# A change to a kernel

A Trainium2 kernel in raw Bass. Each change is traced through the code before it is run; then its result is given, and at the end why.

## The inputs

From the reference program:

~~~python
D_MODEL = 1024
BATCH = 1
SEQ = 512
DEPTH = 2
DEC_BATCH = 8
DEC_SEQ = 4
PAST_LEN = 1024
PAGE_SIZE = 128
N_AB_LAYERS = (DEPTH + 1) // 2
N_C_LAYERS = DEPTH // 2
N_HEADS_A = 8
HEAD_DIM_A = 64
ATTN_W = N_HEADS_A * HEAD_DIM_A
MOBA_BLOCK = 256
MOBA_TOPK = 3
Q_CHUNK = 32
CONV_CH = D_MODEL // 2
CONV_W = 3
IN_AB = 3 * ATTN_W + 3 * CONV_CH
CHUNK_C = 128
N_GROUPS_C = 8
C_WIDTH = D_MODEL
C_GROUP = C_WIDTH // N_GROUPS_C
D_FF = 4 * D_MODEL
EPS = 1e-6
kernel_name = "moba_shortconv_gmlp_hybrid_step"
_drawn_inputs = setup_inputs
def setup_inputs(seed: int = 0) -> dict:
    key = jax.random.key(seed)
    ks = jax.random.split(key, 24)
    n_pages = PAST_LEN // PAGE_SIZE
    n_used = DEC_BATCH * n_pages
    n_pool = n_used + n_used // 4
    page_table = jax.random.permutation(ks[0], n_pool)[:n_used].reshape(DEC_BATCH, n_pages).astype(jnp.int32)
    def nrm(k, shape, scale=1.0):
        return jax.random.normal(k, shape, jnp.float32) * scale
    return {
        "x_prompt": nrm(ks[1], (BATCH, SEQ, D_MODEL)),
        "x_sample": nrm(ks[2], (DEC_BATCH, DEC_SEQ, D_MODEL)),
        "cache_k": nrm(ks[3], (N_AB_LAYERS, n_pool, PAGE_SIZE, N_HEADS_A, HEAD_DIM_A)),
        "cache_v": nrm(ks[4], (N_AB_LAYERS, n_pool, PAGE_SIZE, N_HEADS_A, HEAD_DIM_A)),
        "state_conv": nrm(ks[5], (N_AB_LAYERS, DEC_BATCH, CONV_W - 1, CONV_CH)),
        "page_table": page_table,
        "c_prompt": nrm(ks[6], (BATCH, D_MODEL)),
        "c_sample": nrm(ks[7], (DEC_BATCH, D_MODEL)),
        "norm_g": 1.0 + nrm(ks[8], (DEPTH, 2, D_MODEL), 0.02),
        "w_ada": nrm(ks[9], (DEPTH, D_MODEL, 6 * D_MODEL), D_MODEL ** -0.5),
        "b_ada": nrm(ks[10], (DEPTH, 6 * D_MODEL), 0.02),
        "w_in_ab": nrm(ks[11], (N_AB_LAYERS, D_MODEL, IN_AB), D_MODEL ** -0.5),
        "conv_w": nrm(ks[12], (N_AB_LAYERS, CONV_W, CONV_CH), CONV_W ** -0.5),
        "w_out_ab": nrm(ks[13], (N_AB_LAYERS, ATTN_W + CONV_CH, D_MODEL), (ATTN_W + CONV_CH) ** -0.5),
        "w_in_c": nrm(ks[14], (N_C_LAYERS, D_MODEL, 2 * C_WIDTH), D_MODEL ** -0.5),
        "g_v": 1.0 + nrm(ks[15], (N_C_LAYERS, C_WIDTH), 0.02),
        "w_s": nrm(ks[16], (N_C_LAYERS, N_GROUPS_C, CHUNK_C, CHUNK_C), CHUNK_C ** -0.5),
        "b_s": 1.0 + nrm(ks[17], (N_C_LAYERS, N_GROUPS_C, CHUNK_C), 0.02),
        "w_out_c": nrm(ks[18], (N_C_LAYERS, C_WIDTH, D_MODEL), C_WIDTH ** -0.5),
        "w_ff1": nrm(ks[19], (DEPTH, D_MODEL, D_FF), D_MODEL ** -0.5),
        "w_ff2": nrm(ks[20], (DEPTH, D_FF, D_MODEL), D_FF ** -0.5),
        "g_final": 1.0 + nrm(ks[21], (D_MODEL,), 0.02),
    }
def setup_inputs(seed=0):
    import zlib
    import numpy as np
    out = dict(_drawn_inputs(seed))
    spreads = {}
    factors = {'g_v': 2.883, 'b_s': 7.503, 'g_final': 2.733}
    for name, (base, spread) in spreads.items():
        noise = np.random.default_rng([zlib.crc32(name.encode()), seed]).standard_normal(out[name].shape)
        drawn = base * np.exp(spread * noise) if base else spread * noise
        out[name] = __import__('jax').numpy.asarray(drawn.astype(out[name].dtype))
    for name, factor in factors.items():
        out[name] = (out[name] * factor).astype(out[name].dtype)
    return out
~~~

## The kernel

This version passes the check below. Parts that the changes do not touch are left out, as marked.

~~~python
import concourse.bass as bass
from concourse import mybir
from contextlib import ExitStack
import numpy as np
D = 1024
KC = D // 128
NH, HD = 8, 64
SEQ = 512
NB, NT = 8, 4
PAGE, NPAGES = 128, 8
PAST = PAGE * NPAGES
POOL_PAGES = 80
NTOK = SEQ + NB * NT
# ... lines 14 to 22 left out
def trunk_kernel(nc, a, out):
# ... lines 24 to 42 left out
    y_all = place("y_tok", [128, 5, D], at=H0)
# ... lines 44 to 59 left out
    gf_row = place("gf_row", [128, D], at=A0)
# ... lines 61 to 115 left out
    sq = place("sq", [128, 2, NTOK], at=S0)
# ... lines 117 to 163 left out
    with ctx:
        G = [ctx.enter_context(nc.psum_tensor(f"gemm{i}", [128, 1024], f32)) for i in range(2)]
        XA = ctx.enter_context(nc.psum_tensor("aux_ps", [128, 2, 512], f32))
        ST = ctx.enter_context(nc.psum_tensor("stat_ps", [128, 2, 512], f32))
# ... lines 168 to 176 left out
        ada0_in = [sem(f"ada0_in{k}") for k in range(KC)]
# ... lines 178 to 188 left out
        NORM_KEYS += [("mod", "sq", "acc", "st", "rs") + k for k in (APPLY + EARLY, EARLY, APPLY + EARLY)]
        norm = [{k: sem(f"norm{n}_{k}") for k in keys} for n, keys in enumerate(NORM_KEYS)]
        fin = {k: sem(f"fin_{k}") for k in ("zero", "g", "tp", "cp", "gm", "sq", "rs", "y", "ya")}
        out_done = sem("out_done")
        y_out = sem("y_out")
# ... lines 194 to 226 left out
        def per_row(rows):
            return rows.unsqueeze(2).broadcast_to([128, NB, NT])
        LAST = [(m, None) for m in range(6)] + [(6, 0), (7, 0), (6, 1), (7, 1)]
        TILES = {None: (0, 1, 2, 3, 4), 0: (0, 1), 1: (2, 3, 4)}
        def last_rows(slot, ps):
            return G[slot][:, 256:512] if ps == 0 else G[slot][:, 512:800]
# ... lines 233 to 235 left out
        VB = [XA[:, :, :], ST[:, :, :]]
# ... lines 237 to 266 left out
        ADA1_IN = [(ada0_in[0], 48), (ada0_in[1], 48), (ada0_in[2], 48), (ada0_in[3], 48), (ada_in[0], 16), (ada_in[1], 16),
                   (ada0_in[2], 64), (ada0_in[3], 64)]
        FAST = (1, 2, 3)
        SB0, SB5 = G[0][:, 512 - T0W:512], G[0][:, 512:512 + T0W]
        SB1 = [G[1][:, 512 - T0W:512], G[1][:, 512:512 + T0W]]
        ACT_FORM = [(act_b1, 0, 1), (act_t1, 0, 2), (act_t2, 0, 3), (act_b2, 0, 6), (act_t3, 0, 4), (act_b2, T0W, 6), (None, 0, 5)]
        PAIR_T = [T + 16 * b + 2 * j for T in (T_FF0, T_FF1) for b in FAST for j in range(4)]
        def fast_ix(layer, b):
            return 3 * layer + b - 1
        def w_quarter(buf, p, odd, m):
            return buf[:, p % 2, odd:KC:2, 128 * m:128 * m + 128]
        W_AT = {0: (0, 0), 1: (1, 0), 2: (1, 4), 3: (0, 4), 4: (2, 0), 5: (2, 4), 6: (3, 0)}
        def w_part(buf, k):
            slot, c0 = W_AT[k]
            return buf[:, slot, c0:c0 + 4, :]
        W_RAW = {"b1": (0, (0, 0)), "b21": (3, (1, 0)), "t4": (6, (1, 1))}
        W_SUMS = {"t12": (1, 2, 3), "t3b22": (4, 0, 4)}
        EARLY_FORMS = {"b1": 1, "t12": 2, "b21": 3}
        FIRST_FORMS = {"b1": 1, "b21": 2, "t12": 3}
        def early_form(n, name):
            return 3 * n + (EARLY_FORMS if n % 4 else FIRST_FORMS)[name]
        LATE_FORMS = {"t3b22": 1, "t4": 2}
        EVEN_FORMS, ODD_FORMS = {0: 0, 1: 1, 3: 2, 5: 3}, {1: 0, 2: 1, 4: 2, 6: 3}
        MIX = [0, 4, 5, 1, 6, 2, 7, 3]
        LO_AT = [4, 5, 6, 7, 0, 1, 2, 3]
        def mix_src(c):
            return ab[:, c, :] if c < 4 else ab[:, 8 + c, :]
        block = ctx.enter_context(nc.Block())
        @block.sync
        def _(sp):
            sp.dma_start(c_rows[0:1, :], a["c_prompt"]).then_inc(c_in, 16)
            sp.dma_start(c_rows[1:9, :], a["c_sample"]).then_inc(c_in, 16)
            sp.dma_start(ident[:, :], a["k_ident"]).then_inc(c_in, 16)
            for tt in range(4):
                sp.dma_start(x_tok[:, tt, :], a["x_prompt"][0, 128 * tt:128 * tt + 128, :]).then_inc(x_head if tt < 2 else x_in, 16)
            sp.dma_start(xs_tok[:, :], a["x_sample"].rearrange("b t n -> (b t) n")).then_inc(x_in, 16)
            sp.dma_start(vec_rows[0:96, :], a["b_ada"].rearrange("l (c n) -> (l c) n", n=128)).then_inc(vec_in, 16)
            sp.dma_start(vec_rows[96:128, :], a["norm_g"].rearrange("l s (c n) -> (l s c) n", n=128)).then_inc(vec_in, 16)
            sp.dma_start(vec_rows2[:, :], a["conv_w"].rearrange("l w (c n) -> (l w c) n", n=128)).then_inc(vec_in, 16)
            def load_panel(p, slot, src, wait=True):
                if wait:
                    sp.wait_ge(lo_done, 2 * p - 2)
                sp.dma_start(raw[:, slot, :, :], src).then_inc(raw_in[slot], 16)
            def two_panels(p, view, col, rows=None):
                for s in range(2):
# ... lines 312 to 317 stand in the diff
            load_panel(1, 1, panel["in_ab"][:, :, 256:512], wait=False)
            def load_consts():
                for dst, src in ((dist, "k_dist"), (head_mask, "k_head_mask"), (own_bias, "k_own_bias"), (slopes, "k_slopes"),
                                 (rank4, "k_rank4"), (k_row, "k_row"), (past_off, "k_past_off"),
                                 (slope_row, "k_slope_row"), (rep4, "k_rep4"), (blk_mask, "k_blk_mask"), (tri, "k_tri")):
                    sp.dma_start(dst[:, :], a[src]).then_inc(const_in, 16)
            AB_PANEL = [0, 256, 512, 768, 1024, 1280, 2048, 2304, 2560, 2816, 1536, 1792]
            def ab_panel(p):
                load_panel(p, p % 2, panel["in_ab"][:, :, AB_PANEL[p]:AB_PANEL[p] + 256])
            def k_index(g, quarter):
                m0 = 64 * g + 8 * quarter
                _, page = nc.values_load_multi_w_load_instructions(pages_ix[0:1, m0:m0 + 8], engines=(mybir.EngineType.SP,),
                                                                   min_val=0, max_val=POOL_PAGES - 1)
                return page
            def k_pages(g, quarter, page=None):
                pos = k_pos(g, 8 * quarter)
                page = k_index(g, quarter) if page is None else page
                for i in range(8):
                    sp.wait_ge(page_free, pos + i + 1)
                    sp.dma_start(kv_ring[:, (pos + i) % 8, :],
                                 a["cache_k"][0].rearrange("a p h d -> a p (h d)")[ds(page[i], 1), :, :]
                                 .rearrange("a p n -> (a p) n")).then_inc(pg_in[(pos + i) % 8], 16)
            ab_panel(2)
            sp.wait_ge(ix_in, 16)
            first_pages = k_index(0, 0)
            sp.wait_ge(norm[0]["h"], KC)
            ab_panel(3)
            k_pages(0, 0, first_pages)
            load_consts()
            ab_panel(4)
            k_pages(0, 1)
            k_pages(0, 2)
            ab_panel(5)
            k_pages(0, 3)
            ab_panel(6)
            k_pages(1, 0)
            k_pages(1, 1)
            ab_panel(7)
            k_pages(1, 2)
            k_pages(1, 3)
            ab_panel(8)
            ab_panel(9)
            ab_panel(10)
            ab_panel(11)
            two_panels(12, panel["out_ab"], 0)
            two_panels(14, panel["out_ab"], 512)
            def load_ff(layer, p0):
                for b in range(4):
                    with sp.Fori(0, 2) as i:
                        two_panels(p0 + 8 * b + 2 * i, ff1_v[layer], 1024 * b + 512 * i)
                    with sp.Fori(0, 2) as i:
                        two_panels(p0 + 8 * b + 4 + 2 * i, ff2_v[layer], 512 * i, rows=KC * b)
            load_ff(0, T_FF0 // 2)
            for part, col in ((0, D), (4, 0)):
                with sp.Fori(0, 2) as i:
                    two_panels(T_C // 2 + part + 2 * i, panel["in_c"], col + 512 * i)
# ... lines 374 to 381 stand in the diff
            sp.wait_ge(y_out, 80)
            sp.wait_ge(out_done, 16 * N_STORES)
        @block.gpsimd
        def _(pool):
            def load_parts(c, part):
                pool.wait_ge(ada_used, c - 1)
                pool.dma_start(ada_w[:, c % 2, :].rearrange("p (h n) -> p h n", h=2),
                               ada_half[:, c % 8, part:part + 3:2, :]).then_inc(ada_in[c % 2], 16)
            def load_ada(c, slot, src):
                pool.wait_ge(ada_used, c - 1)
                pool.dma_start(ada_w[:, slot, :], src).then_inc(ada_in[slot], 16)
            ada_half = a["w_ada"][0].rearrange("(k p) (h n) -> p k h n", p=128, n=1024)
            ada_v = [a["w_ada"][l].rearrange("(k p) (g n) -> g p k n", p=128, n=2048) for l in range(2)]
            def add_squares(s, m):
                pool.wait_ge(s["sq"], m + 1)
                if m > 1:
                    pool.wait_ge(s["acc"], m - 1)
                nc.gpsimd.tensor_tensor(ssq[:, :], ssq[:, :], sq[:, m % 2, :], ALU.add).then_inc(s["acc"], 1)
            def norm_apply(nn, chunks=range(KC)):
                s = norm[nn]
                base = SHIFT[nn]
                for c in chunks:
                    if nn == 0 and c == 0:
                        continue
                    if nn == 0 and c == 4:
                        pool.wait_ge(s["mod"], 2)
                    pool.wait_ge(s["u"], c + 1)
                    if nn == 0 and c >= 2:
                        pool.wait_ge(s["h"], c - 1)
                        pool.wait_ge(s["hi"], c - 1)
                    dst = hf[:, c % 2, SEQ:] if nn == 0 else h_all[:, c, SEQ:]
                    nc.gpsimd.tensor_tensor(bt(dst), bt(uu[:, c % 2, SEQ:]),
                                            per_row(amod[:, c, 1:9]), ALU.mult).then_inc(s["sm"], 1)
                    pool.wait_ge(s["sm"], 2 * c + 1)
                    nc.gpsimd.tensor_tensor(bt(dst), bt(dst),
                                            per_row(adaT[:, base + c, 1:9]), ALU.add).then_inc(s["sm"], 1)
            pool.wait_ge(x_head, 32)
            ada_col = a["w_ada"][0].rearrange("(k p) (s h n) -> p k s h n", p=128, h=2, n=512)
            for half in range(2):
                for k in range(KC):
                    pool.dma_start(ADA0[half][k].rearrange("p (s n) -> p s n", s=2),
                                   ada_col[:, k, 0:2, half, :]).then_inc(ada0_in[4 * half + k // 2], 16)
            def load_first(k):
# ... lines 425 to 541 left out
            pool.dma_start(gv_row[:, :], a["g_v"].broadcast_to([128, D])).then_inc(gm_in, 16)
            pool.dma_start(bs_row[:, :, :].rearrange("p g t -> p (g t)"),
                           a["b_s"].rearrange("l g t -> l (g t)").broadcast_to([128, D])).then_inc(gm_in, 16)
# ... lines 545 to 552 left out
            pool.dma_start(gf_row[:, :], a["g_final"].rearrange("(a n) -> a n", a=1).broadcast_to([128, D])).then_inc(fin["g"], 16)
        @block.scalar
        def _(act):
            A = nc.scalar.activation
            def split_hi(u):
# ... lines 558 to 561 left out
                A(w_hi[:, s, :, :], raw[:, (s // 2) % 2, :, 128 * (s % 2):128 * (s % 2) + 128], ACT.Copy).then_inc(hi_done, 1)
# ... lines 563 to 568 left out
            def copy_out(t, slot, dst, idx):
                act.wait_ge(unit_done, UD0 + t + 1)
                A(dst[:, ds(idx, 1), :], gall[slot].unsqueeze(1), ACT.Copy).then_inc(psum_free, 1)
            def relu_at(n, which):
                return 8 * (n // 12 + 1) + 2 * n + which
            def form_hi(n, name):
# ... lines 575 to 585 left out
                if name in W_RAW:
                    act.wait_ge(raw_in[p % 2], 16 * (p // 2 + 1))
                    A(w_part(w_hi, k), w_quarter(raw, p, *src), ACT.Copy).then_inc(done, 1)
                else:
                    act.wait_ge(ws_add, WS_ADD0 + 4 * n + W_SUMS[name][2])
                    A(w_hi[:, slot, :, :], w_sum[:, src:src + 2, :, :].rearrange("p a k n -> p (a k) n"), ACT.Copy).then_inc(done, 1)
            def forms_even_hi(layer, i):
# ... lines 593 to 595 left out
                A(act_b1[:, i, 0, :], h_all[:, 2 * i, 0:T0W], ACT.Copy).then_inc(act_hi, 1)
                act.wait_ge(t_add, T_ADD0 + 4 * Q + 1)
                A(act_t1[:, i, 0, :], t_sum[:, 0, :], ACT.Copy).then_inc(act_hi, 1)
            def forms_odd_hi(layer, i):
                Q, s = 4 * layer + i, norm[1 + 2 * layer]
                act.wait_ge(t_add, T_ADD0 + 4 * Q + 2)
                A(act_t2[:, i, 0, :], t_sum[:, 1, :], ACT.Copy, scale=-1.0).then_inc(act_hi, 1)
                act.wait_ge(t_add, T_ADD0 + 4 * Q + 3)
                A(act_t3[:, i, 0, :], t3_sum[:, i, 1, :], ACT.Copy).then_inc(act_hi, 1)
                act.wait_ge(t_add, T_ADD0 + 4 * Q + 4)
                A(act_t4[i][:, 0, :], t4_sum[i][:, 1, :], ACT.Copy).then_inc(act_hi, 1)
# ... lines 607 to 609 left out
                A(act_b2[:, i, 0, :], h_all[:, 2 * i + 1, :], ACT.Copy).then_inc(act_hi, 1)
            def fast_up(layer, b):
                B = fast_ix(layer, b)
                def seed(n, t):
                    act.wait_ge(prod, PROD0 + 5 * n + 1)
                    act.wait_ge(psum_free, t if n % 4 > 1 else PAIR_T[4 * B] + 2)
                    A(SB1[n % 2], SB0, ACT.Copy).then_inc(bank_cp, 1)
                def keep_p5(n):
                    act.wait_ge(prod, PROD0 + 5 * n + 2)
                    act.wait_ge(c22_sum, C22_SUM0 + n)
                    A(p_cp[:, 0, :], SB5, ACT.Copy).then_inc(bank_cp, 1)
                def keep_u2(n, t):
                    act.wait_ge(prod, PROD0 + 5 * n + 3)
                    act.wait_ge(psum_free, t + 1)
                    A(p_cp[:, 1, :], SB1[n % 2], ACT.Copy).then_inc(bank_cp, 1)
# ... lines 625 to 674 left out
            def ada_copy(g, dst=ada_sb):
                act.wait_ge(ada_used, 8 * g + 8)
                act.wait_ge(ada_tp, g)
                A(dst[:, :], AP[:, :], ACT.Copy).then_inc(ada_copied, 1)
            def square(s, m):
                if m == 0:
                    A(ssq[:, :], x[:, m, :], ACT.Square).then_inc(s["sq"], 1)
# ... lines 682 to 684 left out
                A(sq[:, m % 2, :], x[:, m, :], ACT.Square).then_inc(s["sq"], 1)
# ... lines 686 to 690 left out
            def y_hi(s, c):
                act.wait_ge(s["y"], 2 * c + 2)
                A(hn[:, c, 0, 0:NTOK], uu[:, c % 2, :], ACT.Copy).then_inc(s["yh"], 1)
            def shift_hi(nn, T, groups):
                act.wait_ge(ada_T, groups)
                act.wait_ge(unit_done, UD0 + T)
                A(hn[:, :, 0, NTOK:NTOK + NROW], adaT[:, SHIFT[nn]:SHIFT[nn] + KC, :], ACT.Copy)
                A(hn[:, :, 0, NTOK + NROW:NTOK + NROW + 1], adaT[:, SHIFT[nn]:SHIFT[nn] + KC, 0:1],
                  ACT.Copy).then_inc(norm[nn]["sh"], 1)
# ... lines 700 to 717 left out
            def early_relu(q, s, j, m, n, between=None):
# ... lines 719 to 726 left out
                A(hid[:, ds(m, 1), 0, :], rel[:, s % 2, :].unsqueeze(1), ACT.Square).then_inc(relu_hi, 1)
# ... lines 728 to 732 left out
            def apply_chunk(nn, c):
# ... lines 734 to 744 left out
                A(hn[:, c, 0, 0:NTOK], hf[:, c % 2, :], ACT.Copy).then_inc(s["hi"], 1)
# ... lines 746 to 749 left out
            A(c_tr[:, :, :], AP[:, 0:72].rearrange("p (k r) -> p k r", r=9), ACT.Copy).then_inc(act_c, 1)
# ... lines 751 to 763 left out
            A(rstd[:, 0:SEQ], ST[:, 0, :], ACT.Copy).then_inc(norm[0]["rs"], 1)
            A(rstd[:, SEQ:], ST[:, 1, 0:32], ACT.Copy).then_inc(norm[0]["rs"], 1)
            act.wait_ge(half_pe, 1)
            A(ada_sb[:, 0:256], AP[:, 0:256], ACT.Copy).then_inc(half_cp, 1)
# ... lines 768 to 772 left out
            A(ada_sb[:, 256:512], AP[:, 256:512], ACT.Copy).then_inc(ada_copied, 1)
# ... lines 774 to 786 left out
            def k_even(g, n):
# ... lines 788 to 791 left out
                A(kT[:, :, b, 128 * pg:128 * pg + 128], KTB[0].rearrange("p (r n) -> p r n", r=4), ACT.Copy).then_inc(kt_act, 1)
# ... lines 793 to 795 left out
            def p_copy(g, i):
                act.wait_ge(p_pe, 3 * g + i + 1)
                if i < 2:
                    A(pT[:, g, 4 * i:4 * i + 4, :], TP.rearrange("p (j n) -> p j n", j=4), ACT.Copy).then_inc(p_act, 1)
                else:
                    A(pT_own[:, g, :], TP[0:16, 0:128], ACT.Copy).then_inc(p_act, 1)
# ... lines 802 to 816 left out
            for i in range(4):
                act.wait_ge(tma_pe, i + 1)
                dst = v_own if i < 2 else k_own
                A(dst[:, i % 2, :], TP[0:16, :], ACT.Copy).then_inc(tma_ev, 1)
# ... lines 821 to 825 left out
            for t in range(13, 18):
                if t == 17:
                    act.wait_ge(cv_pe, 1)
                    A(st_T[:, :, :].rearrange("p c r -> p (c r)"), TP[:, 0:64], ACT.Copy).then_inc(cv_ev, 1)
# ... lines 830 to 833 left out
            for i in range(8):
                act.wait_ge(tmb_pe, i + 1)
                dst = k_tok if i < 4 else v_tok
                A(dst[:, i % 4, :], TMB[i], ACT.Copy).then_inc(tmb_ev, 1)
# ... lines 838 to 843 left out
            def mix(n0, n1):
                for c in MIX[n0:n1]:
# ... lines 846 to 849 left out
                    A(mix_hi_t[:, c, :], mix_src(c), ACT.Copy).then_inc(mix_hi, 1)
# ... lines 851 to 853 left out
            def turned(h):
                for n, j in enumerate((2, 0)):
                    act.wait_ge(a_tp, 4 * h + 3 + n)
                    if h >= 2:
                        act.wait_ge(a_o, h // 2)
                    if h == 1:
                        act.wait_ge(out_done, 16 * 12)
                    A(PT[h % 2][:, PTO[j]:PTO[j] + 512 - 128 * j], PTB[h % 2][j][:, 0:512 - 128 * j], ACT.Copy).then_inc(a_ev, 1)
            split_hi(ahead(4, 2))
            copy_out(18, 0, ab, idx_of(18))
            exps(0)
            split_hi(ahead(4, 3))
            exps(1)
            for p in range(NH // 2):
                turned(2 * p)
                turned(2 * p + 1)
                if p == 0:
                    copy_out(19, 0, ab, idx_of(19))
                    split_hi(ahead(5, 0))
                if p == 2:
                    mix(0, 2)
                if p in (1, 2):
                    copy_out(20 + p, 0, ab, idx_of(20 + p))
                if p == 2:
                    mix(2, 5)
                if p < 3:
                    exps(2 * p + 2)
                if p == 3:
                    mix(5, 7)
                act.wait_ge(a_o, p + 1)
                A(ab[:, p, 0:SEQ], OUTB, ACT.Copy).then_inc(a_out, 1)
                if p < 3:
                    exps(2 * p + 3)
                if p == 0:
                    copy_out(20, 0, ab, idx_of(20))
                elif p < 3:
                    split_hi(ahead(5, p))
                if p == 2:
                    copy_out(23, 0, ab, 15)
            mix(7, KC)
            split_hi(ahead(5, 3))
            act.wait_ge(cv_pe, 2)
            A(cv_out[:, :], TP[0:18, :], ACT.Copy).then_inc(cv_ev, 1)
            act.wait_ge(out_done, 16 * 12)
            resid_and_y(T_OUT, 1, 3)
            def token_chunk(n):
                c, ps = LAST[n]
# ... lines 901 to 910 stand in the diff
                    m = 128 if tt < 4 else 32
                    src = VB[n % 2][:, 0, 128 * tt:128 * tt + 128] if tt < 4 else VB[n % 2][0:32, 1, 0:128]
                    ins = A(fin_junk[0:m, tt, :], src, ACT.Square, scale=D ** -0.5, accum_out=fin_ss[0:m, c, tt:tt + 1])
                ins.then_inc(fin["sq"], 1)
            def last_rstd(ps):
                t0, t1 = TILES[ps][0], TILES[ps][-1] + 1
                act.wait_ge(fin["rs"], 3 * ps + 1)
                A(fin_r[:, 1, t0:t1], fin_r[:, 0, t0:t1], ACT.Ln, bias=eps_t[:, 0:1]).then_inc(fin["rs"], 1)
                act.wait_ge(fin["rs"], 3 * ps + 2)
                A(fin_r[:, 2, t0:t1], fin_r[:, 1, t0:t1], ACT.Exp, scale=-0.5).then_inc(fin["rs"], 1)
            def ff(layer, T0):
                q0 = T0 // 4
                ada = layer == 0
                for s in range(8):
                    if s == 7 and ada:
                        ada_copy(3)
                    early_relu(q0 + s // 4, s % 4, 32 * layer + s, s, 8 * layer + s,
                               (lambda: scaled_chunk(1 + 2 * layer, s - 1)) if s else None)
                def down(b):
                    n = 4 * fast_ix(layer, b + 1)
                    for s in range(8):
                        t = T0 + 16 * b + 8 + s
                        if s < 5:
                            step_none(t // 4, t % 4)
                        elif s == 5:
                            form_hi(n, "b1")
                            form_hi(n, "b21")
                        else:
                            form_hi(n, "t12" if s == 6 else "t3b22")
                        if b == 0 and s == 0:
                            scaled_chunk(1 + 2 * layer, KC - 1)
                        if b == 0 and s in ODD_FORMS:
                            forms_odd_hi(layer, ODD_FORMS[s])
                        if b == 0 and s in EVEN_FORMS:
                            forms_even_hi(layer, EVEN_FORMS[s])
                down(0)
                for b in FAST:
                    fast_up(layer, b)
                    if b < 3:
                        down(b)
                if layer == 0:
                    resid_and_y(T0 + 56, 2, 4)
                    return
                act.wait_ge(fin["zero"], 1)
                for n in range(len(LAST)):
                    t = T0 + 56 + n
                    if t + LA < T_END:
                        step_none(t // 4, t % 4)
                    if n >= 1:
                        token_chunk(n - 1)
                    if n == 8:
                        last_rstd(0)
                token_chunk(9)
                last_rstd(1)
# ... lines 965 to 970 stand in the diff
            for t in range(T_C, T_C + 8):
                step_none(t // 4, t % 4)
            def v_rms(tt):
                m = 128 if tt < 4 else 32
                act.wait_ge(v_pe, tt + 1)
                if tt:
                    act.wait_ge(v_act, 3 * tt)
                A(junk[0:m, :], VB[tt % 2][0:m, :, :].rearrange("p a n -> p (a n)"), ACT.Square,
                  accum_out=vst[0:m, 0, tt:tt + 1]).then_inc(v_act, 1)
                act.wait_ge(v_act, 3 * tt + 1)
                A(vst[0:m, 1, tt:tt + 1], vst[0:m, 0, tt:tt + 1], ACT.Ln, bias=eps_t[0:m, 0:1], scale=1.0 / D).then_inc(v_act, 1)
                act.wait_ge(v_act, 3 * tt + 2)
                A(vst[0:m, 2, tt:tt + 1], vst[0:m, 1, tt:tt + 1], ACT.Exp, scale=-0.5).then_inc(v_act, 1)
            for tt in (0, 1):
                v_rms(tt)
            step_none((T_C + 8) // 4, 0)
            for tt in (2, 3, 4):
                v_rms(tt)
            for m in range(8):
                if m:
                    step_none((T_C + 8 + m) // 4, m % 4)
                act.wait_ge(gt_t, 5 * m + 5)
                A(hid[:, m, 0, :], gated[:, :], ACT.Copy).then_inc(g_hi, 1)
            act.wait_ge(out_done, 16 * N_STORES)
            resid_and_y(T_OUTC, 3, 6)
            norm_rstd(norm[3])
            ff(1, T_FF1)
        @block.vector
        def _(dve):
            V = nc.vector
            def split_lo(u):
                q, s = u
                dve.wait_ge(hi_done, 4 * q + s + 1)
                V.tensor_tensor(w_lo[:, s, :, :], raw[:, (s // 2) % 2, :, 128 * (s % 2):128 * (s % 2) + 128],
                                w_hi[:, s, :, :].bitcast(f32), ALU.subtract).then_inc(lo_done, 1)
            def ahead(q, s):
                return (q + (s + LA) // 4, (s + LA) % 4)
            def step_copy(q, s):
                split_lo(ahead(q, s))
            def step_resid(q, s, r, m, gate, last=False, between=None):
                t = 4 * q + s
                if not last:
                    split_lo(ahead(q, s))
# ... lines 1014 to 1025 left out
            def ada_turn(g):
                dve.wait_ge(ada_tp, g + 1)
                for m in range(4):
                    ins = V.tensor_tensor(
                        adaT[:, ds(16 * g, 16), :].rearrange("p (j m) r -> p j m r", m=4)[:, :, m, :],
                        TP[:, 128 * m:128 * m + 128].rearrange("p (j r) -> p j r", j=4)[:, :, 0:9],
                        vec[:, ds(16 * g, 16)].rearrange("p (j m) -> p j m", m=4)[:, :, m].unsqueeze(2).broadcast_to([128, 4, 9]),
                        ALU.add)
                ins.then_inc(ada_T, 1)
            def norm_mod(nn, groups):
# ... lines 1036 to 1038 left out
                V.scalar_tensor_tensor(amod[:, :, :], adaT[:, base + 8:base + 16, :], 1.0,
                                       vec[:, 96 + 8 * nn:104 + 8 * nn].unsqueeze(2).broadcast_to([128, KC, 9]),
# ... lines 1041 to 1053 left out
            def turn_parts(g, bases):
                dve.wait_ge(ada_tp, g + 1)
                for m in range(4):
                    for half, base in enumerate(bases):
                        ins = V.tensor_tensor(
                            adaT[:, base:base + 8, :].rearrange("p (j m) r -> p j m r", m=4)[:, :, m, :],
                            TP[:, 128 * m:128 * m + 128].rearrange("p (j r) -> p j r", j=4)[:, 2 * half:2 * half + 2, 0:9],
                            vec[:, base:base + 8].rearrange("p (j m) -> p j m", m=4)[:, :, m].unsqueeze(2).broadcast_to([128, 2, 9]),
# ... lines 1062 to 1075 left out
            def resid_and_y(T, nn, groups, r0, gate):
# ... lines 1077 to 1086 left out
                for m in range(KC):
                    t = T + m
                    def between():
# ... lines 1090 to 1096 left out
                        if nn == 2 and m == 4:
                            dve.wait_ge(w_pe, 1)
                            for half in range(2):
                                V.tensor_tensor(ws_T[:, 4 * half:4 * half + 4, :],
                                                XA[:, half, :].rearrange("p (g t) -> p g t", g=4),
                                                tri[:, :].unsqueeze(1).broadcast_to([128, 4, 128]), ALU.mult).then_inc(w_dve, 1)
# ... lines 1103 to 1105 left out
            def early_relu(q, s, j, jn, m, n):
# ... lines 1107 to 1121 left out
                V.tensor_tensor(hid[:, ds(m, 1), 1, :], ffv[:, :].unsqueeze(1),
# ... lines 1123 to 1145 left out
            def half_turn(half):
                dve.wait_ge(half_pe, 2) if half == 0 else dve.wait_ge(ada_tp, 1)
                for m in range(2):
                    for part in range(2):
                        base = 8 * part + 4 * half
                        ins = V.tensor_tensor(
# ... lines 1152 to 1154 left out
                            vec[:, base:base + 4].rearrange("p (j m) -> p j m", m=2)[:, :, m].unsqueeze(2).broadcast_to([128, 2, 9]),
# ... lines 1156 to 1159 left out
                V.scalar_tensor_tensor(amod[:, c0:c0 + 4, :], adaT[:, 8 + c0:12 + c0, :], 1.0,
                                       vec[:, 96 + c0:100 + c0].unsqueeze(2).broadcast_to([128, 4, 9]),
# ... lines 1162 to 1188 left out
            def spread_q():
                dve.wait_ge(psum_free, 2 + 4)
                dve.wait_ge(q_rdy, 1)
                for g in range(2):
                    for hh in range(2):
                        rows = slice(64 * hh, 64 * hh + 64)
# ... lines 1195 to 1213 left out
            def two_blocks(g, i):
# ... lines 1215 to 1220 left out
                did(g, V.scalar_tensor_tensor(s_sb[:, 512 * i:512 * i + 512].rearrange("p (b n) -> p b n", b=2),
                                              k_row[:, :].unsqueeze(1).broadcast_to([128, 2, 256]), slope_row[:, 0:1],
# ... lines 1223 to 1240 left out
            def block_maxima(g):
                for blk in range(4):
                    cols = s_sb[:, 256 * blk:256 * blk + 256]
                    did(g, V.tensor_tensor_reduce(out=cols, in0=cols, in1=sm[:, g, 20 + blk:21 + blk].broadcast_to([128, 256]),
# ... lines 1245 to 1264 left out
            def place_o(g):
                dve.wait_ge(o2_pe, g + 1)
                for hh in range(2):
                    rows = slice(64 * hh, 64 * hh + 64)
# ... lines 1269 to 1462 left out
                for j in range(4):
                    n, t = 4 * B + j, PAIR_T[4 * B + j]
                    if j:
                        form_lo(n, "t3b22")
                    if j < 3:
                        weight_sums(n + 1)
                    form_lo(n, "t4")
                    if j:
                        hid_lo(n - 1)
                    if j < 3:
                        form_lo(n + 1, "b1")
                        form_lo(n + 1, "t12")
                    sum_c22(n)
                    if j < 3:
                        form_lo(n + 1, "b21")
                    else:
                        split_lo((u // 4, 0))
                    sum_c12(n, t)
                split_lo((u // 4, 1))
                hid_lo(4 * B + 3)
                split_lo((u // 4, 2))
            def part_resid(t, ps, m, r, gate):
                slot = t % 2
                if t + LA < T_END:
                    split_lo(((t + LA) // 4, (t + LA) % 4))
                dve.wait_ge(unit_done, UD0 + t + 1)
                dve.wait_ge(psum_free, t + 2)
                rows = last_rows(slot, ps)
                xp = x[:, m, 256 * ps:256 * ps + 256]
                if ps == 0:
                    V.scalar_tensor_tensor(xp, rows, adaT[:, gate + m, 0:1], xp, ALU.mult, ALU.add).then_inc(psum_free, 1)
                    return
                V.tensor_tensor(bt(rtmp[:, :]), bt(rows[:, 256:288]), per_row(adaT[:, gate + m, 1:9]),
                                ALU.mult).then_inc(res_tmp, 1)
                V.scalar_tensor_tensor(xp, rows[:, 0:256], adaT[:, gate + m, 0:1], xp, ALU.mult, ALU.add).then_inc(res_tmp, 1)
                dve.wait_ge(res_tmp, 2 * r + 1)
                V.tensor_tensor(x[:, m, SEQ:], x[:, m, SEQ:], rtmp[:, :], ALU.add).then_inc(psum_free, 1)
            def gain(n):
                c, ps = LAST[n]
                cols = slice(128 * c, 128 * c + 128)
                t0, t1 = {None: (0, 4), 0: (0, 2), 1: (2, 4)}[ps]
                dve.wait_ge(fin["cp"], n + 1)
                if ps != 0:
# ... lines 1506 to 1511 stand in the diff
                V.tensor_reduce(fin_r[:, 0, t0:t1], fin_ss[:, :, t0:t1].rearrange("p c t -> p t c"), AX.X,
                                ALU.add).then_inc(fin["rs"], 1)
            def last_scale(tt, ps):
                m = 128 if tt < 4 else 32
                dve.wait_ge(fin["gm"], 8 + 2 * ps)
                dve.wait_ge(fin["rs"], 3 * ps + 3)
                V.tensor_scalar(y_all[0:m, tt, :], y_all[0:m, tt, :], fin_r[0:m, 2, tt:tt + 1], None,
                                ALU.mult).then_inc(fin["y"], 1)
            def ff(layer, T0, R0):
                J = 32 * layer
                q0 = T0 // 4
                gate = 48 * layer + 40
                nn = 1 + 2 * layer
                dve.wait_ge(norm[nn]["rs"], 2)
                for s in range(8):
                    early_relu(q0 + s // 4, s % 4, 32 * layer + s, 32 * layer + s, s, 8 * layer + s)
                    front(nn, s)
                ada = layer == 0
                if ada:
                    ada_turn(3)
                def down(b):
                    n = 4 * fast_ix(layer, b + 1)
                    for s in range(8):
                        t = T0 + 16 * b + 8 + s
                        def between():
                            if s < 5:
                                split_lo(ahead(t // 4, t % 4))
                            elif s == 5:
                                form_lo(n, "b1")
                                form_lo(n, "b21")
                            else:
                                form_lo(n, "t12" if s == 6 else "t3b22")
                            if b == 0 and s in ODD_FORMS:
                                forms_odd(layer, ODD_FORMS[s])
                            if b == 0 and s in EVEN_FORMS:
                                forms_even(layer, EVEN_FORMS[s])
                            if s == 4:
                                dve.wait_ge(norm[nn]["hf"], KC)
                                dve.wait_ge(norm[nn]["sm"], 2 * KC)
                                weight_sums(n, last=False)
                            if s == 5:
                                weight_sums(n, first=False)
                        step_resid(t // 4, t % 4, R0 + 8 * b + s, s, gate, last=True, between=between)
                        if ada and b == 2 and s == 2:
                            ada_turn(4)
                down(0)
                for b in FAST:
                    fast_up(layer, b)
                    if b < 3:
                        down(b)
                if ada:
                    resid_and_y(T0 + 56, 2, 4, R0 + 24, gate)
                    return
                V.memset(fin_ss[:, :, :], 0.0).then_inc(fin["zero"], 1)
                dve.wait_ge(fin["g"], 16)
                for n, (m, ps) in enumerate(LAST):
                    t = T0 + 56 + n
                    if ps is None:
                        step_resid(t // 4, t % 4, R0 + 24 + m, m, gate, last=t + LA >= T_END)
                    else:
                        part_resid(t, ps, m, R0 + 24 + m, gate)
                    if n == 8:
                        last_scale(0, 0)
                        last_scale(1, 0)
                    if n >= 1 and n != 8:
                        gain(n - 1)
# ... lines 1578 to 1584 stand in the diff
            ff(0, T_FF0, 8)
            dve.wait_ge(norm[2]["rs"], 2)
            n_v = [0]
            def v_did(ins):
                n_v[0] += 1
                ins.then_inc(v_t, 1)
            for m in range(KC):
                t = T_C + m
                step_copy(t // 4, t % 4)
                dve.wait_ge(unit_done, UD0 + t + 1)
                v_did(V.tensor_tensor(v_T[:, m, :], gall[t % 2], rstd_c[:, :], ALU.mult))
                v_did(V.tensor_copy(b_col[:, t % 2, :], gb[t % 2]))
                dve.wait_ge(v_t, n_v[0])
                dve.sem_inc(psum_free, 1)
                v_did(V.tensor_scalar(v_T[:, m, 0:SEQ], v_T[:, m, 0:SEQ], b_col[:, t % 2, 0:1], None, ALU.add))
                v_did(V.tensor_tensor(bt(v_T[:, m, SEQ:]), bt(v_T[:, m, SEQ:]), per_row(b_col[:, t % 2, 1:9]), ALU.add))
            assert n_v[0] == 4 * KC
            dve.wait_ge(w_pe, 2)
            V.tensor_tensor(ws_blk[:, :, :].rearrange("p g (b t) -> p g b t", t=NT),
                            AP[0:32, 0:32].rearrange("p (g t) -> p g t", t=NT).unsqueeze(2).broadcast_to([32, 8, 8, NT]),
                            blk_mask[:, :].rearrange("p (b t) -> p b t", t=NT).unsqueeze(1).broadcast_to([32, 8, 8, NT]),
                            ALU.mult).then_inc(w_dve, 1)
            dve.wait_ge(gm_in, 32)
            def v_norm(tt):
                m = 128 if tt < 4 else 32
                dve.wait_ge(v_act, 3 * tt + 3)
                dst = vn[:, tt, :] if tt < 4 else vns[:, :]
                V.scalar_tensor_tensor(dst, VB[tt % 2][0:m, :, :].rearrange("p a n -> p (a n)"), vst[0:m, 2, tt:tt + 1],
                                       gv_row[0:m, :], ALU.mult, ALU.mult).then_inc(v_dve, 1)
            def gate(g):
                dve.wait_ge(g_pe, g + 1)
                V.tensor_tensor(gate_s[:, g % 2, 0:SEQ].rearrange("p (a n) -> p a n", n=128),
                                VB[g % 2][:, 0, :].rearrange("p (a n) -> p a n", n=128),
                                bs_row[:, g, :].unsqueeze(1).broadcast_to([128, 4, 128]), ALU.add).then_inc(g_s, 1)
                V.tensor_tensor(bt(gate_s[:, g % 2, SEQ:]), bt(VB[g % 2][:, 1, 0:32]),
                                bs_row[:, g, 0:NT].unsqueeze(1).broadcast_to([128, NB, NT]), ALU.add).then_inc(g_s, 1)
            for tt in (0, 1):
                v_norm(tt)
            split_lo(ahead((T_C + 8) // 4, 0))
            for tt in (2, 3, 4):
                v_norm(tt)
            gate(0)
            for m in range(8):
                t = T_C + 8 + m
                if m:
# ... lines 1630 to 1652 left out
        def _(pe):
# ... lines 1654 to 1709 left out
            def norm_stats(s):
                pe.wait_ge(s["acc"], 6)
                pe.wait_ge(s["sq"], 7)
                for out, cols in zip(STB, (slice(0, T0W), slice(T0W, NTOK))):
                    mm(out, ones[:, :], ssq[:, cols], start=True, stop=False)
                pe.wait_ge(s["sq"], 8)
                for out, cols in zip(STB, (slice(0, T0W), slice(T0W, NTOK))):
                    ins = mm(out, ones[:, :], sq[:, 1, cols], start=False, stop=True)
# ... lines 1718 to 1726 left out
            def half_products(half, ks=range(KC)):
                if half:
                    pe.wait_ge(half_cp, 1)
                for k in ks:
                    pe.wait_ge(ada0_in[4 * half + k // 2], 32)
# ... lines 1732 to 1798 left out
            def quarter_scores(g, quarter):
# ... lines 1800 to 1803 left out
                cols = slice(256 * (quarter % 2), 256 * (quarter % 2) + 256)
                for pr in range(4):
                    for b in range(4):
                        ins = mm(ST[32 * b:32 * b + 32, quarter // 2, cols], q_bd[:, g, pr, 32 * b:32 * b + 32],
# ... lines 1808 to 1915 left out
            def score(p, e, i):
                rows = slice(64 * e, 64 * e + 64)
# ... lines 1918 to 2001 left out
            def token_turn(n, T):
                c, ps = LAST[n]
                pe.wait_ge(psum_free, 2 + T + n + 1)
                if n >= 2:
                    pe.wait_ge(fin["sq"], n - 1)
                for tt in TILES[ps]:
                    if tt < 4:
                        ins = tr(VB[n % 2][:, 0, 128 * tt:128 * tt + 128], tok(x, c, tt), ident[:, :])
                    else:
                        ins = tr(VB[n % 2][0:32, 1, 0:128], x[:, c, SEQ:], ident[:, :])
                ins.then_inc(fin["tp"], 1)
            def part_unit(t, m, ps, k_turn, turn):
                cols = slice(0, 256) if ps == 0 else slice(256, NTOK)
                if ps == 0:
                    pe.wait_ge(lo_done, t + 1)
                pe.wait_ge(psum_free, t + 1)
                for k in range(KC):
                    if k == k_turn:
                        token_turn(turn, T_FF1 + 56)
                    for w, part in ((w_hi, 0), (w_hi, 1), (w_lo, 0)):
                        ins = mm(last_rows(t % 2, ps), w[:, m % 4, k, :], hid[:, k, part, cols],
# ... lines 2023 to 2060 left out
            def ff(layer, T0, nn):
# ... lines 2062 to 2106 left out
                for n, (m, ps) in enumerate(LAST):
                    t = T0 + 56 + n
                    if ps is None:
# ... lines 2110 to 2115 left out
                    else:
                        part_unit(t, m, ps, 3 if n == 8 else 5, n - 1)
# ... lines 2118 to 2122 left out
            def v_turn(tt):
# ... lines 2124 to 2128 left out
                for ch in range(KC):
                    m = 128 if tt < 4 else 32
                    src = tok(v_T, ch, tt) if tt < 4 else v_T[:, ch, SEQ:]
                    ins = tr(VB[tt % 2][0:m, ch // 4, 128 * (ch % 4):128 * (ch % 4) + 128], src, ident[:, :])
                ins.then_inc(v_pe, 1)
            def spatial(g):
# ... lines 2135 to 2137 left out
                for tt in range(4):
                    mm(VB[g % 2][:, 0, 128 * tt:128 * tt + 128], vn[:, tt, 128 * g:128 * g + 128], ws_T[:, g, :],
                       start=True, stop=True)
                mm(VB[g % 2][:, 1, 0:32], vns[:, 128 * g:128 * g + 128], ws_blk[:, g, :], start=True, stop=True).then_inc(g_pe, 1)
# ... lines 2142 to 2155 left out
def kernel(x_prompt, x_sample, cache_k, cache_v, state_conv, page_table, c_prompt, c_sample, norm_g, w_ada, b_ada,
# ... lines 2157 to 2170 left out
    consts = {
# ... lines 2172 to 2175 left out
        "k_row": _np.broadcast_to(_np.arange(256) - 255, (128, 256)),
        "k_slope_row": (slope[row_h] / SCALE)[:, None],
        "k_past_off": -(PAST + row_t[:, None] - 256 * _np.arange(4)[None, :] - 255) * slope[row_h][:, None] / SCALE,
        "k_slopes": _np.broadcast_to(slope / SCALE, (128, NH)),
        "k_rank4": _np.broadcast_to(_np.arange(1, 5), (128, 4)),
# ... lines 2181 to 2198 left out
    shapes = [("y_prompt", (1, SEQ, D)), ("y_sample", (NB, NT, D)),
# ... lines 2200 to 2207 left out
~~~

## The check

Each version is built for the chip and then run in the instruction-level simulator with its race detector on. The run must end, and the outputs must be finite and agree with the reference within bounds. A version can fail by a data race, a semaphore race, a deadlock, NaN or inf, wrong values, a read of memory that it has not written, or a refusal by the build. The simulator fills memory that was never written with NaN and refuses most reads of bytes that still belong to an earlier tile. The race detector takes semaphore waits and drains, with what follows from them, as order. Queue order serves between TensorE's matmuls and transposes, except in the row-tile case below; on another engine it does not order a compute instruction's write after an earlier compute instruction's read, whatever the distance. It also counts as data races, when nothing orders them, two engines on one PSUM bank and 32-partition quadrant, reads included; two matmuls from different row tiles of one tiling mode into one bank and quadrant; and two Pool instructions in which different Q7 cores both read or both write the same 16 partitions, the cores being counted from each operand's start partition. A wait on an engine's compute instruction covers its earlier compute instructions. Most reads of SBUF or PSUM bytes last written under another tensor's name are refused, padding included.

## Change 1, to the kernel above

~~~diff
--- before.py
+++ after.py
@@ -312,6 +312,7 @@
                     src = view[:, :, ds(col + 256 * s, 256)] if rows is None else view[:, ds(rows, KC), ds(col + 256 * s, 256)]
                     load_panel(p + s, s, src)
             sp.wait_ge(x_head, 32)
+            sp.wait_ge(ada0_in[1], 32)
             load_panel(0, 0, panel["in_ab"][:, :, 0:256], wait=False)
             sp.dma_start(pages_ix[:, :], a["page_order"]).then_inc(ix_in, 16)
             sp.wait_ge(ada0_in[5], 32)
@@ -374,8 +375,8 @@
             with sp.Fori(0, 2) as i:
                 two_panels(T_OUTC // 2 + 2 * i, panel["out_c"], 512 * i)
             load_ff(1, T_FF1 // 2)
-            for tt in range(4):
-                sp.wait_ge(fin["ya"], 1) if tt == 3 else sp.wait_ge(fin["y"], tt + 1)
+            for tt in range(3):
+                sp.wait_ge(fin["y"], tt + 1)
                 sp.dma_start(out["y_prompt"][0, 128 * tt:128 * tt + 128, :], y_all[:, tt, :]).then_inc(y_out, 16)
             sp.wait_ge(fin["y"], 4)
             sp.dma_start(out["y_sample"].rearrange("b t n -> (b t) n"), y_all[0:32, 4, :]).then_inc(y_out, 16)
@@ -901,10 +902,11 @@
                 act.wait_ge(fin["tp"], n + 1)
                 cols = slice(128 * c, 128 * c + 128)
                 t0, t1 = {None: (0, 4), 0: (0, 2), 1: (2, 4)}[ps]
-                if ps != 0:
-                    A(y_all[0:32, 4, cols], VB[n % 2][0:32, 1, 0:128], ACT.Copy)
-                A(y_all[:, t0:t1, cols], VB[n % 2][:, 0, 128 * t0:128 * t1].rearrange("p (t n) -> p t n", n=128),
-                  ACT.Copy).then_inc(fin["cp"], 1)
+                if n < len(LAST) - 1:
+                    if ps != 0:
+                        A(y_all[0:32, 4, cols], VB[n % 2][0:32, 1, 0:128], ACT.Copy)
+                    A(y_all[:, t0:t1, cols], VB[n % 2][:, 0, 128 * t0:128 * t1].rearrange("p (t n) -> p t n", n=128),
+                      ACT.Copy).then_inc(fin["cp"], 1)
                 if n:
                     act.wait_ge(fin["sq"], n)
                 for tt in TILES[ps]:
@@ -965,6 +967,8 @@
                 act.wait_ge(fin["gm"], 10)
                 act.wait_ge(fin["rs"], 6)
                 A(y_all[:, 3, :], y_all[:, 3, :], ACT.Copy, scale=fin_r[:, 2, 3:4]).then_inc(fin["ya"], 1)
+                act.wait_ge(fin["ya"], 1)
+                act.dma_start(out["y_prompt"][0, 384:512, :], y_all[:, 3, :]).then_inc(y_out, 16)
             norm_rstd(norm[1])
             ff(0, T_FF0)
             norm_rstd(norm[2], rstd_c)
@@ -1506,6 +1510,14 @@
                     V.tensor_tensor(y_all[0:32, 4, cols], y_all[0:32, 4, cols], gf_row[0:32, cols], ALU.mult)
                 V.tensor_tensor(y_all[:, t0:t1, cols], y_all[:, t0:t1, cols],
                                 gf_row[:, cols].unsqueeze(1).broadcast_to([128, t1 - t0, 128]), ALU.mult).then_inc(fin["gm"], 1)
+            def gain_turned(n):
+                c, ps = LAST[n]
+                cols = slice(128 * c, 128 * c + 128)
+                t0, t1 = (2, 4)
+                dve.wait_ge(fin["tp"], n + 1)
+                V.tensor_tensor(y_all[0:32, 4, cols], VB[n % 2][0:32, 1, 0:128], gf_row[0:32, cols], ALU.mult)
+                V.tensor_tensor(y_all[:, t0:t1, cols], VB[n % 2][:, 0, 128 * t0:128 * t1].rearrange("p (t n) -> p t n", n=128),
+                                gf_row[:, cols].unsqueeze(1).broadcast_to([128, t1 - t0, 128]), ALU.mult).then_inc(fin["gm"], 1)
             def last_sum(ps):
                 t0, t1 = TILES[ps][0], TILES[ps][-1] + 1
                 dve.wait_ge(fin["sq"], 8 + 2 * ps)
@@ -1578,7 +1590,7 @@
                     if n == 7:
                         gain(7)
                         last_sum(0)
-                gain(9)
+                gain_turned(9)
                 last_sum(1)
                 last_scale(2, 1)
                 last_scale(4, 1)
~~~

### Trace

1. The hunks, in order.
 a. SP: `sp.wait_ge(ada0_in[1], 32)` is added before the panel 0 load. It touches only that semaphore and SP's issue order.
 b. SP: the y_prompt stores now run for tt 0, 1, 2. The wait on `fin["ya"]` and the store of tile 3 leave this queue.
 c. ACT `token_chunk`: both PSUM-to-`y_all` copies and the `fin["cp"]` increment are skipped when n = 9.
 d. ACT, end of `ff(1)`: a wait on `fin["ya"]` and a DMA of `y_all[:, 3, :]` that increments `y_out` by 16.
 e. DVE: new `gain_turned(n)`. It waits on `fin["tp"]`, reads `VB[n % 2]` and `gf_row`, writes `y_all` and increments `fin["gm"]`.
 f. DVE: `gain(9)` becomes `gain_turned(9)`.

2. Hunk a: can the wait hang or be miscounted? Pool issues the ADA0 loads with `.then_inc(ada0_in[4 * half + k // 2], 16)`. In half 0, k = 2 and k = 3 both add 16 to `ada0_in[1]`, giving 32. Pool reaches them after `pool.wait_ge(x_head, 32)`, and SP has issued the two x_head loads before its new wait. `ADA1_IN` shows a later increment to 48. PE waits for 32 on the same semaphore in `half_products`. The code that issues the later load is left out, so its exact ordering is not seen; a value above 32 still satisfies a wait for 32. No cycle appears: the first ADA0 DMAs need nothing from panel 0.

3. Hunks b and d: is the `y_out` total still 80? SP stores tiles 0, 1 and 2 (48), then y_sample (64), and ACT stores tile 3 (80). The only printed wait on `y_out` is `sp.wait_ge(y_out, 80)`, which is the full sum, so no partial count is relied on. `fin["y"]` reaches 4 through `last_scale` of tiles 0, 1, 2 and 4, which meets SP's waits for 1, 2, 3 and 4. The ACT DMA reads tile 3 after `act.wait_ge(fin["ya"], 1)`, which the scaling activation raises at completion. A DMA from the ACT queue with equal dtypes on both sides is legal. The destination `out["y_prompt"][0, 384:512, :]` is the same 128 rows as tt = 3 before.

4. Hunk c: the count of `fin["cp"]`. Chunks 0 to 8 increment it, for a total of 9. `gain(n)` waits for n + 1. The DVE loop calls gain(n - 1) for n = 1 to 7, gain(7) additionally at n = 7, and gain(8) at n = 9, whose wait is for 9. The old wait for 10 was in gain(9), which is gone. This closes without a hang. `fin["gm"]` gets 8 increments from chunks 0 to 7, one from gain(8) and one from gain_turned(9), total 10; `last_scale(2, 1)` waits for 8 + 2 = 10 and ACT waits for 10.

5. Hunk e, operands. `LAST[9]` is (7, 1), so c = 7, cols are 896:1024 and (t0, t1) = (2, 4) agrees with `TILES[1]`. n % 2 = 1 selects `VB[1]`, which is `ST[:, :, :]`. The first instruction reads `ST[0:32, 1, 0:128]`; the second reads `ST[:, 0, 256:512]` viewed as [128, 2, 128]. Each has one PSUM input and one SBUF input, which VectorE may take. The output in `y_all` has the matching shape, and the product is turned x times gain, as before. `gf_row` is loaded: `dve.wait_ge(fin["g"], 16)` stands earlier on the queue.

6. Who writes those PSUM bytes, and is the read ordered after it? PE's `token_turn(9)` transposes tiles 2, 3 and 4 into `VB[1]` and puts `fin["tp"]` on the last one, giving 10. `dve.wait_ge(fin["tp"], n + 1)` waits for 10. The read after write is ordered.

7. Do the `y_all` writes meet another writer? ACT no longer writes column block 7 of tiles 2, 3 and 4. The ACT scaling of tile 3 waits for gm 10, after the DVE multiply, and SP's stores come after `last_scale`. Older uses of these bytes by ACT lie before its chunk 8 copy, which gain(8) waited for. Nothing suspicious remains in SBUF.

8. Does another engine use the two banks of ST while DVE reads them? ACT's `token_chunk(9)` runs `act.wait_ge(fin["tp"], 10)`, skips the copies, then `act.wait_ge(fin["sq"], 9)`. It then goes over tt = 2, 3, 4. For tt = 2 it reads `VB[1][:, 0, 256:384]`, for tt = 3 `VB[1][:, 0, 384:512]`, and for tt = 4 `VB[1][0:32, 1, 0:128]`, as Square with `accum_out`. So ACT reads ST bank 0 on all four quadrants and bank 1 on quadrant 0, exactly where DVE reads.

9. Is there an order between the two? ACT to DVE: the increment `fin["sq"]` to 10 comes after the squares, and DVE waits for it in `last_sum(1)` (8 + 2 = 10). That call stands after `gain_turned(9)`. Gain(8) waited for cp 9, which lies before these squares. DVE to ACT: the first ACT wait on gm 10 is after token_chunk(9) and `last_rstd(1)`. The squares themselves wait only for tp 10 and sq 9. Both engines are released by the same tp 10, and no wait separates them. Previously DVE read only `y_all` here, with ACT as the sole reader of the bank.

10. Does reading on both sides excuse it? The Trainium skill, PSUM page, says that any two different engines on one bank and 32-partition quadrant collide, ScalarE read with VectorE read included, and that colliding reads return wrong data. The check counts the pair as a data race. Disjoint timing by luck gives no ordering edge.

11. Weighing: SBUF ordering, counts, operands and output totals all hold. The unordered pair in steps 8 and 9 is visible in printed lines and exists on every schedule. Sums and values would otherwise be right, so neither a hang nor wrong values is expected ahead of it. The forecast is a PSUM bank conflict on ST between the DVE multiplies of `gain_turned(9)` and the ACT squares of `token_chunk(9)`.

Verdict before the run: it fails with a data race (chance of passing: 4 in 100).

### Result

The version failed with a data race.

~~~text
PsumBankConflict: PSUM bank conflict (core 0): Activation READ(stat_ps) and the earlier DVE READ(stat_ps) both use PSUM bank 6, partitions 0-31, and nothing orders them: the earlier instruction is DVE instruction #1389 and engine Activation is only synchronized with DVE instructions through #1385.
Prior Instruction I-8143 : DVE TensorTensor out=[dt.float32@y_tok_55_set+2944:[[5120, 128], [1024, 2], [1, 128]]] in=[dt.float32@stat_ps_set+256:[[1024, 128], [1, 256]], dt.float32@gf_row_70_set+896:[[1024, 128], [0, 2], [1, 128]]] op=AluOpType.mult  update:S[fin_gm]++1
Current Instruction I-5353 : ACT Activation wait:S[fin_sq]>=9 out=[dt.float32@fin_junk_85_set+256:[[640, 128], [1, 128]], dt.float32@fin_ss_86_set+37:[[40, 128], [1, 1]]] in=[dt.float32@stat_ps_set+256:[[1024, 128], [1, 128]], 0, 0.03125, 0] func=ActivationFunctionType.Square 
~~~

## Trying a fix

Steps 8 and 9 found it: `gain_turned(9)`'s last multiply (DVE #1389) and the tt = 2 square (`stat_ps_set+256`) share bank 6, while Activation knows DVE only through #1385. `last_sum(1)` already waits for `fin["sq"]` 10, so moving it first supplies the order.

~~~diff
--- before.py
+++ after.py
@@ -1591,6 +1591,6 @@
                         gain(7)
                         last_sum(0)
+                last_sum(1)
                 gain_turned(9)
-                last_sum(1)
                 last_scale(2, 1)
                 last_scale(4, 1)
~~~

The wait for `fin["sq"]` 10 follows all three squares, and both PSUM multiplies now stand behind it on DVE. The squares need only `fin["tp"]` 10 and `fin["sq"]` 9, so no cycle forms. The reduction needs nothing from the multiplies, and `last_rstd(1)` touches only `fin_r`. Counts stay at 10 for gm and 6 for rs. The remaining risk is a later fault, in the ACT store or the closing waits, that the stopped run hid. Chance of passing: 94 in 100.

The patched version passed the check.

The run confirms that the order closes the bank conflict and that no further fault shows; the patched version was not run on a chip. The patch cures the fault and keeps the change whole. It gives up the overlap of the multiplies with the squares. Instead of the move, and with `gain_turned(9)` left in front of `last_sum(1)`, a wait in ACT for `fin["gm"]` 10 before chunk 9's squares would also serve (not run); on top of the move it would deadlock, since `last_sum(1)` waits for those squares. `last_rstd(1)` touches more than `fin_r`: it reads `bias=eps_t[:, 0:1]`.

## Why change 1 failed

The rule is in the check and in the Trainium skill's PSUM page: two engines on one bank and quadrant collide, reads included. Before the change ACT copied the tile out and DVE read only `y_all`, behind `fin["cp"]`, so ACT alone read the bank. On a chip an overlap raises `PSUM_COLLISION` and mostly returns wrong data, so it would harm (not run).

The trace in hindsight. The forecast was right, for the true cause. Steps 8 and 9 decided it. Recounted: `fin["gm"]` 8 + 1 + 1 = 10, `fin["cp"]` 9, `y_out` 5 * 16 = 80, `ada0_in[1]` 32. The run confirms the bank 6 pair; the overlap in the other bank of `ST` on quadrant 0 is likely a like conflict, but the message does not name it. Step 2 left the later load's ordering unseen; the patched version keeps that wait, the moved store and the skipped copies and passes, which settles those doubts for the check.

To carry over. When a consumer is moved from an SBUF copy to the PSUM tile itself, list every other engine that still reads or writes that bank and quadrant, and find an order, from a wait or a drain and what follows from them, between each pair. A shared wait on the producer orders neither reader against the other.
